# A change to a kernel

A Trainium2 kernel in raw Bass. Each change is traced through the code before it is run; then its result is given, and at the end why.

## The inputs

From the reference program:

~~~python
D_MODEL = 1024
BATCH = 1
SEQ = 1024
DEPTH = 2
DEC_BATCH = 8
DEC_SEQ = 8
PAST_LEN = 4096
PAGE_SIZE = 128
N_META = 16
W_A = D_MODEL // 4
W_B = D_MODEL // 4
W_C = D_MODEL // 2
D_MIX = W_A + W_B + W_C
H_A = 4
BW_A = W_A // H_A
CONV_W = 4
LRU_C = 8.0
HD_B = 64
H_B = W_B // HD_B
LORA_W = 32
LORA_A = 32
GN_EPS = 64e-5
H_C = 8
V_DIM = W_C // H_C
NOPE_DIM = 64
ROPE_DIM = 32
Q_RANK = D_MODEL // 4
KV_RANK = D_MODEL // 4
ROPE_THETA = 10000.0
Q_BLOCK = 128
ATTN_SCALE = (NOPE_DIM + ROPE_DIM) ** -0.5
DN_ALPHA = (2 * DEPTH) ** 0.25
DN_BETA = (8 * DEPTH) ** -0.25
_SEG = (W_A, W_A, W_B, W_B, Q_RANK, KV_RANK, ROPE_DIM, W_C)
D_IN = sum(_SEG)
SPLIT_IDX = tuple(int(i) for i in np.cumsum(_SEG)[:-1])
F32 = jnp.float32
NEG_INF = -1e30
kernel_name = 'hymba_rglru_rwkv7_mla_step'
~~~

The reference program's inputs, by name, type and shape:

~~~text
x_prompt: float32 [1, 1024, 1024]
x_sample: float32 [8, 8, 1024]
cache_ckv: float32 [2, 320, 128, 256]
cache_krope: float32 [2, 320, 128, 32]
state_conv: float32 [2, 8, 3, 256]
state_lru: float32 [2, 8, 256]
state_shift: float32 [2, 8, 256]
state_wkv: float32 [2, 8, 4, 64, 64]
page_table: int32 [8, 32]
meta_tokens: float32 [16, 1024]
w_in: float32 [2, 1024, 2080]
conv_w: float32 [2, 4, 256]
conv_b: float32 [2, 256]
lru_wr: float32 [2, 4, 64, 64]
lru_br: float32 [2, 256]
lru_wi: float32 [2, 4, 64, 64]
lru_bi: float32 [2, 256]
lru_lambda: float32 [2, 256]
rk_mix: float32 [2, 5, 256]
rk_wr: float32 [2, 256, 256]
rk_wk: float32 [2, 256, 256]
rk_wv: float32 [2, 256, 256]
rk_w0: float32 [2, 256]
rk_w1: float32 [2, 256, 32]
rk_w2: float32 [2, 32, 256]
rk_a0: float32 [2, 256]
rk_a1: float32 [2, 256, 32]
rk_a2: float32 [2, 32, 256]
rk_kk: float32 [2, 256]
rk_ka: float32 [2, 256]
rk_rk: float32 [2, 4, 64]
rk_gn_g: float32 [2, 256]
rk_gn_b: float32 [2, 256]
q_norm: float32 [2, 256]
kv_norm: float32 [2, 256]
w_uq: float32 [2, 256, 768]
w_uk: float32 [2, 256, 8, 64]
w_uv: float32 [2, 256, 8, 64]
w_out: float32 [2, 1024, 1024]
ln_g: float32 [2, 1024]
ln_b: float32 [2, 1024]
~~~

## The kernel

This version passes the check below. Parts that the changes do not touch are left out, as marked.

~~~python
from contextlib import ExitStack
import numpy as np
import concourse.bass as bass
from concourse import mybir
F32 = mybir.dt.float32
I32 = mybir.dt.int32
U32 = mybir.dt.uint32
ALU = mybir.AluOpType
ACT = mybir.ActivationFunctionType
AX = mybir.AxisListType.X
P = 128
DEPTH = 2
# ... lines 13 to 16 left out
NB, TS = 8, 8
NS = NB * TS
T = TP + NS
NG = 3
G = T // NG
GP = TP - 2 * G
WA = 256
CW = 4
LRU_C = 8.0
H_B, HD = 4, 64
LORA = 32
GN_EPS = 64e-5
H_C, NOPE, ROPE, VD = 8, 64, 32, 64
R = 256
# ... lines 31 to 35 left out
Z_TILES = ["ua0", "ua1", "kr", "ckv0", "ckv1", "cq0", "cq1", "ub0", "ub1",
# ... lines 37 to 41 left out
CH = 32
RT_P = -(-TP // P)
RT = RT_P + NB * CH // P
RROWS = RT * P
RS0 = RT_P * P
PF = {}
for _n, _w in (("conv_w", 2 * CW), ("conv_b", 2), ("br", 2), ("bi", 2), ("lam", 2), ("mix", 10),
               ("qn", 2), ("kvn", 2)):
    PF[_n] = sum(w for _, w in PF.values()), _w
# ... lines 51 to 54 left out
C_ROPE = C_SQ
C_ROW = C_ROPE + T
C_NEW = C_ROW + RT
C_EPS = C_NEW + NS
C_N = C_EPS + 4
KEYS = 4
def constants():
# ... lines 62 to 76 left out
    inv = np.power(np.float32(10000.0), np.float32(-2.0) * np.arange(half, dtype=np.float32) / np.float32(ROPE))
# ... lines 78 to 92 left out
def carve(work, *shapes):
    at, out = 0, []
    for shape in shapes:
        n = int(np.prod(shape))
        v = work[:, at:at + n]
        at += n
        if len(shape) == 2:
            v = v.rearrange("p (a b) -> p a b", a=shape[0])
        elif len(shape) == 3:
            v = v.rearrange("p (a b c) -> p a b c", a=shape[0], b=shape[1])
        elif len(shape) == 4:
            v = v.rearrange("p (a b c d) -> p a b c d", a=shape[0], b=shape[1], c=shape[2])
        out.append(v)
    assert at <= WORK, at
    return out
def par(m, name, n):
    a = PF[name][0] + n
    return m.pfs[:, a:a + 1]
class Memory:
    pass
def decoder(nc, consts, xT, x_tok, w_z, lru_w, pf, prow, lnrow, sconv, slru, sshift,
# ... lines 114 to 116 left out
    with ctx:
# ... lines 118 to 126 left out
        def sb(name, shape, dt=F32):
            return ctx.enter_context(nc.sbuf_tensor(name, shape, dt))
        m.layer_sems = []
        def sem(name, per_layer=True):
            s = ctx.enter_context(nc.semaphore(name))
            if per_layer:
                m.layer_sems.append(s.num)
            return s
        m.sem = sem
        m.psum = ctx.enter_context(nc.psum_tensor("psum", [P, 8, 512], F32))
        m.bank = [m.psum[:, i, :] for i in range(8)]
        m.const = sb("const_sb", [P, C_N])
        m.mixed = sb("mixed", [P, DK, T])
        m.ub = sb("ub", [P, 2, 1 + RROWS])
# ... lines 141 to 145 left out
        m.pfs = sb("pfs", [P, NPF])
# ... lines 147 to 152 left out
        with nc.Block() as block:
            @block.sync
            def _(sp):
                sp.dma_start(m.const[:, :], m.consts).then_inc(s_const, 16)
# ... lines 157 to 181 left out
def project_block(nc, m):
    sem, layer, const = m.sem, m.layer, m.const
# ... lines 184 to 209 left out
    mixed, ub, ckv, cq, kr = m.mixed, m.ub, m.ckv, m.cq, m.kr
# ... lines 211 to 221 left out
    with nc.Block() as block:
        @block.sync
        def _(sp):
            sp.dma_start(m.pfs[:, :], m.pf[layer]).then_inc(s_par, 16)
# ... lines 226 to 254 left out
        def _(pool):
# ... lines 256 to 258 left out
            for i, x in enumerate((ckv, cq)):
                pool.wait_ge(s_ze, Z_TILES.index(("ckv1", "cq1")[i]) + 1)
                for n in range(NG):
                    if i or n:
                        pool.wait_ge(s_aux, AUX_AT["norm", i] + n)
# ... lines 264 to 273 left out
        def _(pe):
            for job, i in Z_JOBS:
                if job == "z":
# ... lines 277 to 281 left out
                    rows = slice(64, P) if Z_TILES[i] == "kr" else slice(0, P)
# ... lines 283 to 304 left out
        def _(act):
            act.wait_ge(s_par, N_PAR)
            nc.scalar.activation(lam[:, 0, :], m.pfs[:, PF["lam"][0]:PF["lam"][0] + 2], ACT.Abs).then_inc(s_lam, 1)
            act.wait_ge(s_lam, 1)
            nc.scalar.activation(lam[:, 1, :], lam[:, 0, :], ACT.Exp, scale=-1.0).then_inc(s_lam, 1)
            act.wait_ge(s_c8, 1)
            nc.scalar.activation(lam[:, 3, :], lam[:, 2, :], ACT.Ln).then_inc(s_lam, 1)
            for job, i in Z_JOBS:
                name = Z_TILES[i]
                if job == "z":
# ... lines 315 to 317 left out
                    for n in range(NG):
                        src = bank[n][:, 0:G]
# ... lines 320 to 337 left out
                if job == "gate":
                    for n in range(6):
                        act.wait_ge(s_aux, AUX_AT[job, i] + n + 1)
                        nc.scalar.activation((r_sb, i_sb)[n // 3][:, i, span(n % 3)], aux[n % 2][:, 0:G],
                                             ACT.Sigmoid, bias=par(m, ("br", "bi")[n // 3], i)).then_inc(s_auxe, 1)
                if job == "tanh":
                    act.wait_ge(s_c8, 6)
                    act.wait_ge(s_auxe, 12)
                    for b in range(2):
                        nc.scalar.activation(th[:, b, :], r_sb[:, b, :], ACT.Tanh,
                                             scale=c8[:, 1, b:b + 1]).then_inc(s_tanh, 1)
                if job == "exp":
                    act.wait_ge(s_tanh, 2)
                    for b in range(2):
                        nc.scalar.activation(r_sb[:, b, :], r_sb[:, b, :], ACT.Exp,
                                             scale=c8[:, 0, b:b + 1]).then_inc(s_exp, 1)
# ... lines 354 to 357 left out
                if job == "norm":
                    for n in range(NG):
# ... lines 360 to 363 left out
                        nc.scalar.activation(root[:, k % 2, :], aux[(AUX_AT[job, i] + n) % 2][:, 0:G], ACT.Sqrt,
                                             scale=1.0 / R, bias=const[:, C_EPS:C_EPS + 1]).then_inc(s_auxe, 1)
        @block.vector
        def _(dve):
            chain = [0]
            def link(ins):
                chain[0] += 1
                ins.then_inc(s_dve, 1)
                dve.wait_ge(s_dve, chain[0])
            nc.vector.memset(ua[:, :, 0:CX], 0.0)
            dve.wait_ge(s_lam, 2)
            nc.vector.tensor_scalar(lam[:, 2, :], lam[:, 1, :], 1.0, None, ALU.add).then_inc(s_c8, 1)
            dve.wait_ge(s_lam, 3)
            nc.vector.tensor_scalar(lam[:, 4, :], lam[:, 2, :], -1.0, 1e-30, ALU.add, ALU.max).then_inc(s_c8, 1)
# ... lines 378 to 384 left out
            nc.vector.tensor_tensor(lam[:, 7, :], lam[:, 5, :], lam[:, 6, :], ALU.add).then_inc(s_c8, 1)
# ... lines 386 to 404 left out
            nc.vector.tensor_tensor(kr[64:96, :], kr[64:96, :], mixed[64:96, 5, :], ALU.add).then_inc(s_kr, 1)
# ... lines 406 to 411 left out
            def normalise(i):
                x, gain = (ckv, "kvn") if i == 0 else (cq, "qn")
                for n in range(NG):
                    k = NG * i + n
                    dve.wait_ge(s_auxe, AUX_AT["norm", i] + n + 1)
# ... lines 417 to 423 left out
            for b in range(2):
                dve.wait_ge(s_mult, b + 1)
                a, bb = r_sb[:, b, :], i_sb[:, b, :]
# ... lines 427 to 432 left out
                nc.vector.tensor_tensor(smp(bb)[:, :, 0:1], smp(bb)[:, :, 0:1], sl, ALU.add)
                link(nc.vector.memset(first, 0.0))
                link(nc.vector.tensor_tensor_scan(xc[:, b, :], a, bb, 0.0, ALU.mult, ALU.add))
                nc.vector.tensor_copy(hend[:, b, 0:1], xc[:, b, TP - 1:TP])
                nc.vector.tensor_copy(hend[:, b, 1:1 + NB].rearrange("p (s o) -> p s o", o=1),
                                      smp(xc[:, b, :])[:, :, TS - 1:TS]).then_inc(s_h, 1)
            for b in range(2):
# ... lines 440 to 456 stand in the diff
    s_mix = sem("s_mix")
    s_lo1 = sem("s_lo1")
    s_lo1e = sem("s_lo1e")
    s_rkv = sem("s_rkv")
    s_rkve = sem("s_rkve")
    s_lo2 = sem("s_lo2")
    s_lo2e = sem("s_lo2e")
    s_ex = sem("s_ex")
    s_sg = sem("s_sg")
    s_cum = sem("s_cum")
    s_p = sem("s_p2")
    s_ss = sem("s_ss")
    s_rn = sem("s_rn")
    s_km = sem("s_km")
    s_pk = sem("s_pk")
    s_keys = sem("s_keys")
# ... lines 473 to 476 left out
    s_prode = sem("s_prode")
    s_pe = {k: sem("s_pe_" + k) for k in SOLVE}
    s_ev = {k: sem("s_ev_" + k) for k in SOLVE}
    s_z0 = sem("s_z0")
    s_rd = sem("s_rd")
# ... lines 482 to 490 stand in the diff
    s_ofe = sem("s_ofe")
    s_dve = sem("s_dve2")
    s_pool = sem("s_pool2")
# ... lines 494 to 506 stand in the diff
        return x.rearrange("p (o n) -> p o n", o=1).to_broadcast([P, 2, P])
    def heads(x):
        return x.rearrange("p (h j) -> p h j", h=H_B)
    def per_head(x):
        return x.rearrange("p (h o) -> p h o", o=1).to_broadcast([P, H_B, HD])
    def prm(n, k=1):
        return prow[:, n:n + k, :].rearrange("p a b -> p (a b)")
    def head(hf, p):
        return slice((2 * hf + p) * HD, (2 * hf + p + 1) * HD)
    def chunk(t, c):
        return t * (P // CH) + c
    NP_CH = RT_P * P // CH
    def state_in(q):
        return s_run[:, q % 2] if q < NP_CH else s_in[:, q - NP_CH]
    def state_out(q):
        return s_run[:, (q + 1) % 2] if q < NP_CH - 1 else s_out[:, q - NP_CH + 1]
    def run(stages):
        for stage, t, k in RWKV_ORDER:
            if stage in stages:
                stages[stage](t, k)
    with nc.Block() as block:
        @block.sync
        def _(sp):
            for dst, src in ((rkw, m.rk_w), (w1, m.rk_w1), (w2[0:LORA], m.rk_w2), (prow, m.prow), (s_in, m.swkv)):
                sp.dma_start(dst, src[layer]).then_inc(s_ld, 16)
            sp.wait_ge(s_state, RT * P // CH + 1)
            sp.dma_start(m.o_wkv[layer], s_out).then_inc(s_sto, 16)
            sp.wait_ge(s_sto, 16)
        @block.gpsimd
        def _(pool):
            chain = [0]
            def link(ins):
# ... lines 539 to 548 stand in the diff
                link(nc.gpsimd.tensor_tensor(rk, r_sb, km, ALU.mult))
                nc.gpsimd.tensor_tensor(rk, rk, prm(4), ALU.mult)
                nc.gpsimd.tensor_tensor(bh[:, b], bb, dec[:, 3], ALU.mult)
                nc.gpsimd.tensor_tensor(kh[:, b], km, dec[:, 3], ALU.mult)
                nc.gpsimd.tensor_tensor(rt, r_sb, dec[:, 0], ALU.mult).then_inc(s_pk, 1)
            def norm(t, _):
                pool.wait_ge(s_var, t + 1)
# ... lines 556 to 562 stand in the diff
            def proj(t, _):
                pe.wait_ge(s_mix, t + 1)
                if t >= 1:
                    pe.wait_ge(s_fla, t)
                    pe.wait_ge(s_flv, t)
                    pe.wait_ge(s_p, t)
                for i, x in enumerate((1, 4)):
                    for k in range(2):
                        last = nc.tensor.matmul(bank[5][0:LORA, i * P:(i + 1) * P], w1[:, k, i * LORA:(i + 1) * LORA],
                                                xm[:, x, k, :], start=k == 0, stop=k == 1)
# ... lines 573 to 577 left out
                last.then_inc(s_rkv, 1)
            def lora(t, _):
# ... lines 580 to 584 left out
            def decay(t, _):
                pe.wait_ge(s_sg, t + 1)
                pe.wait_ge(s_rkve, t + 1)
# ... lines 588 to 594 left out
            def flip(t, _):
                pe.wait_ge(s_keys, t + 1)
                pe.wait_ge(s_pk, t + 1)
                pe.wait_ge(s_p, t + 1)
                for hf in range(2):
                    for i, x in enumerate((nkt[:, t % 2], rt, bt, kt)):
                        last = nc.tensor.transpose(bank[5 + hf][:, i * P:(i + 1) * P], x[:, hf * P:(hf + 1) * P],
                                                   ident)
                last.then_inc(s_fl, 1)
# ... lines 604 to 611 stand in the diff
                f = fm[:, t % 2, hf]
                for p in range(2):
                    r = slice(64 * p, 64 * p + 64)
                    for i in range(2):
                        last = nc.tensor.matmul(bank[p][:, i * 2 * P:(i + 1) * 2 * P], f[r, (2 + i) * P:(3 + i) * P],
# ... lines 617 to 623 left out
                        last = nc.tensor.matmul(bank[2 + hf][:, p * P:(p + 1) * P], lhs[:, hf, p, :],
                                                rhs[:, hf, p, :], start=True, stop=True)
                    last.then_inc(s_pe[name], 1)
                return stage
            def turn(t, hf):
# ... lines 629 to 640 stand in the diff
                    if zi == 0:
                        pe.wait_ge(s_z0, 2 * t + hf + 1)
                    pe.wait_ge(before, 2 * t + hf + 1)
                    for p in range(2):
                        nc.tensor.transpose(bank[2 + hf][:, p * P:(p + 1) * P], power[:, hf, p, :], ident)
# ... lines 646 to 650 left out
            def inv(t, hf):
                pe.wait_ge(s_ev["n8"], 2 * t + hf + 1)
# ... lines 653 to 655 left out
                last.then_inc(s_pe["inv"], 1)
            def sol(t, hf):
                pe.wait_ge(s_ev["inv"], 2 * t + hf + 1)
# ... lines 659 to 668 left out
            def eys(t, hf):
                pe.wait_ge(s_ev["y"], 2 * t + hf + 1)
                for p in range(2):
                    last = nc.tensor.matmul(out_both(hf, p), net[:, hf, p, :], both(y, hf, p), start=True, stop=True)
                last.then_inc(s_pe["ey"], 1)
            def wus(t, hf):
                pe.wait_ge(s_ev["ey"], 2 * t + hf + 1)
                for p in range(2):
                    last = nc.tensor.matmul(out_both(hf, p), z[:, hf, 3, p * P:(p + 1) * P], both(ey, hf, p),
                                            start=True, stop=True)
                last.then_inc(s_pe["wu"], 1)
            def wts(t, hf):
                pe.wait_ge(s_ev["wu"], 2 * t + hf + 1)
                nc.tensor.transpose(bank[2 + hf][:, 0:P], wu[:, hf, 0, :], ident).then_inc(s_pe["wt"], 1)
            def read(t, c):
# ... lines 684 to 701 stand in the diff
                if q >= 1:
                    pe.wait_ge(s_state, q + 1)
                rows = slice(CH * c, CH * (c + 1))
                for hf in range(2):
                    for p in range(2):
# ... lines 707 to 727 stand in the diff
                 "n2": square("n2", ndt, nd, s_ev["turn"]), "n2t": turn_and_add("n2t", n2, 0, s_ev["n2"]),
                 "n4": square("n4", n2t, n2, s_ev["n2t"]), "n4t": turn_and_add("n4t", n4, 1, s_ev["n4"]),
                 "n8": square("n8", n4t, n4, s_ev["n4t"]), "inv": inv, "y": sol, "ey": eys, "wu": wus, "wt": wts,
                 "read": read, "write": write, "out": out, "gate": gate})
        @block.scalar
        def _(act):
            bank = m.bank
            def proj(t, _):
                act.wait_ge(s_lo1, t + 1)
                nc.scalar.activation(tw[0:LORA, 0, :], bank[5][0:LORA, 0:P], ACT.Tanh)
                nc.scalar.copy(tw[0:LORA, 1, :], bank[5][0:LORA, P:2 * P]).then_inc(s_lo1e, 1)
                act.wait_ge(s_rkv, t + 1)
                if t >= 1:
                    act.wait_ge(s_keys, t)
# ... lines 742 to 758 stand in the diff
            def turn(t, hf):
                act.wait_ge(s_pe["turn"], 2 * t + hf + 1)
                nc.scalar.copy(nd[:, hf].rearrange("p a b -> p (a b)"), bank[2 + hf][:, 0:2 * P])
                nc.scalar.copy(akv[:, hf].rearrange("p a b -> p (a b)"), bank[2 + hf][:, 2 * P:3 * P]) \
                    .then_inc(s_ev["turn"], 1)
            def take(name, to, w=2 * P):
                def stage(t, hf):
                    act.wait_ge(s_pe[name], 2 * t + hf + 1)
# ... lines 767 to 780 stand in the diff
            chain = [0]
            def link(ins):
# ... lines 783 to 799 stand in the diff
            def decay(t, _):
# ... lines 801 to 834 stand in the diff
            def prod(t, hf):
                dve.wait_ge(s_prod, 2 * t + hf + 1)
                ab = m.psum[:, 0:2, 0:P]
                nc.vector.tensor_tensor(ndt[:, hf], ab, halves(sqc(C_MD)), ALU.mult)
# ... lines 839 to 845 stand in the diff
            def turn(t, hf):
                dve.wait_ge(s_prode, 2 * t + hf + 1)
                nc.vector.tensor_tensor(z[:, hf, 0, :].rearrange("p (a n) -> p a n", a=2), ndt[:, hf],
                                        halves(ident), ALU.add).then_inc(s_z0, 1)
            def factor(name, zi, turned, before):
                def stage(t, hf):
# ... lines 852 to 857 left out
                    nc.vector.tensor_tensor(z[:, hf, zi + 1, :], z[:, hf, zi, :], bank[2 + hf][:, at:at + 2 * P],
                                            ALU.add).then_inc(s_ev[name], 1)
                return stage
            def wus(t, hf):
                dve.wait_ge(s_pe["wu"], 2 * t + hf + 1)
                nc.vector.tensor_tensor(wu[:, hf].rearrange("p a b -> p (a b)"), y[:, hf].rearrange("p a b -> p (a b)"),
# ... lines 864 to 870 stand in the diff
                    m.psum[rows, 0:2, 0:P].rearrange("p b (f j) -> p b f j", f=2),
                    wu[rows, :, 1, :].rearrange("p f (b j) -> p b f j", b=2), ALU.add).then_inc(s_u, 1)
            def write(t, c):
                q = chunk(t, c)
# ... lines 875 to 887 stand in the diff
                for h in range(H_B):
# ... lines 889 to 905 stand in the diff
                    nc.vector.tensor_tensor(y_, y_, src[:, :, 0:n], ALU.mult).then_inc(s_ofe, 1)
                else:
                    lo = TP + (t - RT_P) * (P // CH) * TS
                    for k in range(2):
                        y_ = m.mixed[:, 2 + k, lo:lo + P // CH * TS].rearrange("p (s t) -> p s t", t=TS)
                        last = nc.vector.tensor_tensor(
                            y_, y_, src[:, k, :].rearrange("p (s t) -> p s t", t=CH)[:, :, 0:TS], ALU.mult)
# ... lines 913 to 919 stand in the diff
PAIRS = H_C // 2
def prompt_block(nc, m):
    sem, layer, const = m.sem, m.layer, m.const
    s_wt = sem("s_wt")
    s_v = sem("s_v")
# ... lines 925 to 936 left out
    s_p = sem("s_p")
# ... lines 938 to 947 left out
    ident = const[:, 0:P]
# ... lines 949 to 956 left out
    def keys(t):
        lo, n = Q_TILES[t]
        return lo + n
# ... lines 960 to 963 left out
    per_head = sum(n_groups(t) for t in range(n_q))
    def group_at(h, t):
        return h * per_head + sum(n_groups(u) for u in range(t))
    def project(pe, h):
        if h >= 1:
            pe.wait_ge(s_p, n_q * h)
            pe.wait_ge(s_pte, per_head * h)
# ... lines 971 to 987 left out
    def scores(pe, h, t):
# ... lines 989 to 996 left out
        if i >= 2:
            pe.wait_ge(s_p, i - 1)
# ... lines 999 to 1004 left out
    def weigh(pe, h, t):
        i = n_q * h + t
        lo, n = Q_TILES[t]
        pe.wait_ge(s_p, i + 1)
# ... lines 1009 to 1026 left out
    def maxima(dve, link, h, t):
# ... lines 1028 to 1032 left out
        if i >= 2:
            dve.wait_ge(s_p, i - 1)
# ... lines 1035 to 1040 left out
    def finish(dve, link, h, t):
        i = n_q * h + t
        lo, n = Q_TILES[t]
        for g in range(n_groups(t)):
# ... lines 1045 to 1051 left out
            src = m.bank[4 + at % 2][:, 0:c * P].rearrange("p (c n) -> p c n", c=c)
            nc.vector.tensor_copy(dst[0:w, :, 0:n], src[0:w, :, 0:n]).then_inc(s_pte, 1)
        k = len(parts(t))
        if k > 1:
            link(nc.vector.tensor_reduce(sm[0:n, 3:4], rsum[0:n, i % 2, 0:k], AX, ALU.add))
            src = sm[0:n, 3:4]
        else:
            src = rsum[0:n, i % 2, 0:1]
# ... lines 1060 to 1063 left out
    with nc.Block() as block:
# ... lines 1065 to 1097 left out
        def _(act):
            for t, (lo, n) in enumerate(Q_TILES):
                act.wait_ge(s_v, t + 1)
                nc.scalar.copy(val[0:n, t, :], m.bank[6 + t % 2][0:n, :]).then_inc(s_ve, 1)
            for h in range(H_C):
# ... lines 1103 to 1115 left out
                for t in range(n_q):
# ... lines 1117 to 1125 left out
                    last.then_inc(s_p, 1)
# ... lines 1127 to 1129 left out
            def link(ins):
                chain[0] += 1
                ins.then_inc(s_dve, 1)
                dve.wait_ge(s_dve, chain[0])
# ... lines 1134 to 1158 left out
def sample_block(nc, m):
    sem, layer, const = m.sem, m.layer, m.const
# ... lines 1161 to 1191 left out
    ident = const[:, 0:P]
# ... lines 1193 to 1208 left out
        last = nc.tensor.transpose(m.bank[base + 2][:, 0:P], pgr[:, b % 2, g, :], ident)
        last.then_inc(s_kt, 1)
    def scores(pe, b, g):
# ... lines 1212 to 1218 left out
        nc.tensor.matmul(m.bank[6][:, 0:PG * NS], ktr[:, i % 2, :], qrr[:, b, :], start=True, stop=False,
                         skip_group_check=True)
# ... lines 1221 to 1281 left out
    with nc.Block() as block:
# ... lines 1283 to 1334 left out
        def _(act):
            def spread_out(b):
                act.wait_ge(s_mb, b + 1)
                nc.scalar.copy(mbc[:, b % 2, :], m.bank[7][:, 0:NS]).then_inc(s_mbe, 1)
            def probabilities(b):
                act.wait_ge(s_sub, b + 1)
                nc.scalar.activation(st[:, b % 2, :, :], st[:, b % 2, :, :], ACT.Exp, scale=SCALE).then_inc(s_e, 1)
            for i in range(N_G * NB):
# ... lines 1343 to 1348 left out
                nc.scalar.copy(ktr[:, i % 2, :], m.bank[base + 2][:, 0:P]).then_inc(s_ker, 1)
# ... lines 1350 to 1356 left out
        def _(dve):
            chain = [0]
            def link(ins):
                chain[0] += 1
                ins.then_inc(s_dve, 1)
                dve.wait_ge(s_dve, chain[0])
            def by_query(x):
                return x.rearrange("p g q -> p q g")
            def maxima(b):
# ... lines 1366 to 1369 left out
                nc.vector.tensor_tensor(own[0:TS], m.bank[6][0:TS, 0:NS], own[0:TS], ALU.add).then_inc(s_sce, 1)
# ... lines 1371 to 1378 left out
            def subtract(b):
                dve.wait_ge(s_mbe, b + 1)
                nc.vector.tensor_tensor(st[:, b % 2], st[:, b % 2],
                                        mbc[:, b % 2:b % 2 + 1, :].to_broadcast([P, NK, NS]),
                                        ALU.subtract).then_inc(s_sub, 1)
            def sums(b):
                dve.wait_ge(s_e, b + 1)
                nc.vector.tensor_reduce(ssum, by_query(st[:, b % 2]), AX, ALU.add).then_inc(s_sum, 1)
            def latents(b):
                dve.wait_ge(s_ol, b + 1)
                link(nc.vector.reciprocal(linv, m.bank[7][:, 2 * NS:3 * NS]))
                nc.vector.tensor_tensor(olat[:, :, :, q_of(b)], m.bank[7][:, 0:2 * NS]
                                        .rearrange("p (k h t) -> p k h t", k=2, h=H_C),
                                        linv.rearrange("p (o h t) -> p o h t", o=1, h=H_C)
                                        .to_broadcast([P, 2, H_C, TS]), ALU.mult).then_inc(s_ole, 1)
# ... lines 1394 to 1424 left out
def output_block(nc, m):
    sem, layer, const = m.sem, m.layer, m.const
# ... lines 1427 to 1439 left out
    xT, wo, lnr, xin, h, stats, mv = carve(
# ... lines 1441 to 1443 left out
    ident = const[:, 0:P]
# ... lines 1445 to 1449 left out
    with nc.Block() as block:
# ... lines 1451 to 1499 left out
        def _(pool):
            for t, (lo, n) in enumerate(TOK_TILES):
                pool.wait_ge(s_var, t + 1)
                nc.gpsimd.tensor_tensor(mv[0:n, t % 2, 3:4], mv[0:n, t % 2, 2:3],
                                        const[0:n, C_EPS + 1:C_EPS + 2], ALU.pow).then_inc(s_rstd, 1)
# ... lines 1505 to 1510 left out
            def link(ins):
                chain[0] += 1
                ins.then_inc(s_dve, 1)
                dve.wait_ge(s_dve, chain[0])
# ... lines 1515 to 1538 left out
def kernel(**inputs):
# ... lines 1540 to 1550 left out
    def rows(a):
# ... lines 1552 to 1554 left out
    ua, ga, ub, gb, cq, ckv, kr, gc = [_np.arange(a, b) for a, b in zip(seg[:-1], seg[1:])]
    swap = _np.concatenate([_np.arange(ROPE // 2, ROPE), _np.arange(ROPE // 2)])
    cols = _np.concatenate([ua, kr, kr[swap], ckv, cq, ub, ga, gb, gc])
    head = _np.concatenate([_np.arange(NOPE + ROPE), NOPE + swap])
# ... lines 1559 to 1625 left out
~~~

## The check

Each version is built for the chip and then run in the instruction-level simulator with its race detector on. The run must end, and the outputs must be finite and agree with the reference within bounds. A version can fail by a data race, a semaphore race, a deadlock, NaN or inf, wrong values, a read of memory that it has not written, or a refusal by the build. The simulator fills memory that was never written with NaN and refuses most reads of bytes that still belong to an earlier tile. The race detector takes semaphore waits and drains, with what follows from them, as order. Queue order serves between TensorE's matmuls and transposes, except in the row-tile case below; on another engine it does not order a compute instruction's write after an earlier compute instruction's read, whatever the distance. It also counts as data races, when nothing orders them, two engines on one PSUM bank and 32-partition quadrant, reads included; two matmuls from different row tiles of one tiling mode into one bank and quadrant; and two Pool instructions in which different Q7 cores both read or both write the same 16 partitions, the cores being counted from each operand's start partition. A wait on an engine's compute instruction covers its earlier compute instructions. Most reads of SBUF or PSUM bytes last written under another tensor's name are refused, padding included.

## Change 1, to the kernel above

~~~diff
--- before.py
+++ after.py
@@ -440,17 +440,25 @@
                 dve.wait_ge(s_ze, Z_TILES.index("g0") + b + 1)
                 nc.vector.tensor_tensor(mixed[:, b, :], mixed[:, b, :], xc[:, b, :], ALU.mult)
 SOLVE = ["turn", "n2", "n2t", "n4", "n4t", "n8", "inv", "y", "ey", "wu", "wt"]
-BACK = [("prod", 0), ("prod", 1)] + [(s, hf) for s in SOLVE for hf in range(2)] + \
-       [(s, c) for c in range(P // CH) for s in ("read", "write")] + [("out", 0), ("norm", 0), ("gate", 0)]
-FRONT_AFTER = {("prod", 1): "mix", ("turn", 1): "proj", ("n2t", 1): "lora", ("n4t", 1): "decay",
-               ("inv", 1): "keys", ("read", 1): "flip"}
-FRONT = ["mix", "proj", "lora", "decay", "keys", "flip"]
-RWKV_ORDER = [(f, 0, 0) for f in FRONT]
-for _t in range(RT):
-    for _s, _k in BACK:
-        RWKV_ORDER.append((_s, _t, _k))
-        if (_s, _k) in FRONT_AFTER and _t + 1 < RT:
-            RWKV_ORDER.append((FRONT_AFTER[_s, _k], _t + 1, 0))
+BESIDE = {
+    "turn": [("read", -1, 0)],
+    "n2": [("write", -1, 0)],
+    "n2t": [("read", -1, 1), ("lora", 1, 0)],
+    "n4": [("write", -1, 1)],
+    "n4t": [("read", -1, 2), ("decay", 1, 0)],
+    "n8": [("write", -1, 2)],
+    "inv": [("read", -1, 3), ("keys_norm", 1, 0)],
+    "y": [("write", -1, 3), ("out", -1, 0), ("keys_unit", 1, 0)],
+    "ey": [("norm", -1, 0), ("keys_decay", 1, 0)],
+    "wu": [("scale", -1, 0), ("bonus", 1, 0)],
+    "wt": [("mix", 2, 0), ("gate", -1, 0), ("flip", 1, 0)]}
+FRONT = ["mix", "proj", "lora", "decay", "keys_norm", "keys_unit", "keys_decay", "bonus", "flip"]
+RWKV_ORDER = [(f, 0, 0) for f in FRONT] + [("mix", 1, 0)]
+for _t in range(RT + 1):
+    _steps = [("prod", 0, 0), ("proj", 1, 0), ("prod", 0, 1)]
+    for _s in SOLVE:
+        _steps += [(_s, 0, 0), (_s, 0, 1)] + BESIDE[_s]
+    RWKV_ORDER += [(_s, _t + _d, _k) for _s, _d, _k in _steps if 0 <= _t + _d < RT]
 def rwkv_block(nc, m):
     sem, layer, const = m.sem, m.layer, m.const
     s_ld = sem("s_ld2")
@@ -482,9 +490,9 @@
     s_u = sem("s_u")
     s_wr = sem("s_wr")
     s_state = sem("s_state")
-    s_o1 = sem("s_o1")
     s_o2 = sem("s_o2")
     s_var = sem("s_var2")
+    s_cen = sem("s_cen")
     s_gr = sem("s_gr")
     s_on = sem("s_on")
     s_of = sem("s_of")
@@ -494,13 +502,14 @@
     s_sto = sem("s_sto2")
     (rkw, w1, w2, prow, s_in, s_out, s_run, du, xm, tw, r_sb, k_sb, v_sb, wa, sg, logd, dec, kk, sq, ss, bb, km,
      rk, sc4, nkt, bt, kt, rt, bh, kh, bonus, fm, pc, ndt, nd, net, akt, n2, n2t, n4, n4t, n8, z, y, ey, wu, qm,
-     akv, wt, u, o1, ob, stats, mv, on) = carve(
+     akv, wt, u, ob, stats, mv, on) = carve(
         m.work, (2, 3, WA), (2, 2 * LORA), (2, WA), (7, WA), (NB, 2, HD), (1 + NB, 2, HD), (2, 2, HD), (2, P),
-        (5, 2, P), (2, P), (WA,), (WA,), (2, WA), (2 * WA,), (2, WA), (WA,), (4, WA), (WA,), (WA,), (4, 4),
+        (5, 2, P), (2, P), (WA,), (WA,), (3, WA), (2 * WA,), (WA,), (WA,), (4, WA), (WA,), (WA,), (4, 4),
         (WA,), (WA,), (WA,), (2, 4), (2, WA), (WA,), (WA,), (WA,), (2, WA), (2, WA), (2, WA), (2, 2, 4 * P),
-        (2, 2, P // CH), *([(2, 2, P)] * 9), (2, 4, 2 * P), *([(2, 2, P)] * 3), (2, 4, P), (2, 2, HD), (2, P),
-        (2, P), (WA,), (WA,), (4, 6), (4, 4), (WA,))
+        (3, 2, P // CH), *([(2, 2, P)] * 9), (2, 4, 2 * P), *([(2, 2, P)] * 3), (2, 2, 4 * P), (2, 2, HD), (2, P),
+        (2, P), (WA,), (4, 6), (4, 4), (WA,))
     ident = const[:, 0:P]
+    LOGD = 0.5 * float(np.exp(-0.5))
     def sqc(n):
         return const[:, n * P:(n + 1) * P]
     def halves(x):
@@ -539,10 +548,23 @@
                 chain[0] += 1
                 ins.then_inc(s_pool, 1)
                 pool.wait_ge(s_pool, chain[0])
-            def keys(t, _):
+            def mix(t, _):
+                c = t * P
+                now, prev = m.ub[:, :, 1 + c:1 + c + P], m.ub[:, :, c:c + P]
+                if t >= 1:
+                    pool.wait_ge(s_rkv, t)
+                link(nc.gpsimd.tensor_tensor(du, prev, now, ALU.subtract))
+                a = PF["mix"][0]
+                gains = m.pfs[:, a:a + 10].rearrange("p (i k o) -> p i k o", i=5, o=1).to_broadcast([P, 5, 2, P])
+                link(nc.gpsimd.tensor_tensor(xm, du.rearrange("p (o k) n -> p o k n", o=1)
+                                             .to_broadcast([P, 5, 2, P]), gains, ALU.mult))
+                nc.gpsimd.tensor_tensor(xm, xm, now.rearrange("p (o k) n -> p o k n", o=1)
+                                        .to_broadcast([P, 5, 2, P]), ALU.add).then_inc(s_mix, 1)
+            def keys_norm(t, _):
                 pool.wait_ge(s_ss, t + 1)
                 nc.gpsimd.tensor_tensor(ss[:, 1, :], ss[:, 0, :], const[:, C_EPS + 1:C_EPS + 2]
                                         .to_broadcast([P, 4]), ALU.pow).then_inc(s_rn, 1)
+            def keys_decay(t, _):
                 pool.wait_ge(s_km, t + 1)
                 pool.wait_ge(s_p, t + 1)
                 b = t % 2
@@ -556,7 +578,7 @@
                 nc.gpsimd.tensor_tensor(mv[:, :, 3], mv[:, :, 2], const[:, C_EPS + 1:C_EPS + 2]
                                         .to_broadcast([P, 4]), ALU.pow).then_inc(s_gr, 1)
             pool.wait_ge(s_ld, 16 * 5)
-            run({"keys": keys, "norm": norm})
+            run({"mix": mix, "keys_norm": keys_norm, "keys_decay": keys_decay, "norm": norm})
         @block.tensor
         def _(pe):
             bank = m.bank
@@ -604,8 +626,8 @@
             def prod(t, hf):
                 if hf == 0:
                     pe.wait_ge(s_fla, t + 1)
-                    if t >= 1:
-                        pe.wait_ge(s_o1, t)
+                    if t >= 2:
+                        pe.wait_ge(s_ofe, t - 1)
                 else:
                     pe.wait_ge(s_flv, t + 1)
                     pe.wait_ge(s_prode, 2 * t + 1)
@@ -629,12 +651,12 @@
                 n = 2 * t + hf + 1
                 pe.wait_ge(s_prode, n)
                 if t >= 1:
-                    pe.wait_ge(s_on if hf == 0 else s_ofe, t)
+                    pe.wait_ge(s_ev["wt"], 2 * t - 1 + hf)
                 for p in range(2):
                     nc.tensor.transpose(bank[2 + hf][:, p * P:(p + 1) * P], ndt[:, hf, p, :], ident)
                 for p in range(2):
                     last = nc.tensor.matmul(bank[2 + hf][:, 2 * P + p * HD:2 * P + (p + 1) * HD], akt[:, hf, p, :],
-                                            v_sb[:, t % 2, head(hf, p)], start=True, stop=True)
+                                            v_sb[:, t % 3, head(hf, p)], start=True, stop=True)
                 last.then_inc(s_pe["turn"], 1)
             def turn_and_add(name, power, zi, before):
                 def stage(t, hf):
@@ -684,18 +706,21 @@
                 q = chunk(t, c)
                 if c == 0:
                     pe.wait_ge(s_ev["wt"], 2 * t + 2)
-                    pe.wait_ge(s_prode, 2 * t + 2)
-                pe.wait_ge(s_state, q + 1) if q < NP_CH else None
+                    pe.wait_ge(s_prode, 2 * min(t + 2, RT))
+                if q < NP_CH:
+                    pe.wait_ge(s_state, q + 1)
                 rows = slice(CH * c, CH * (c + 1))
                 for hf in range(2):
                     for p in range(2):
                         r = slice(64 * p, 64 * p + 64)
                         nc.tensor.matmul(bank[p][rows, hf * HD:(hf + 1) * HD], wt[r, hf, rows], state_in(q)[r, hf, :],
-                                         start=True, stop=True)
+                                         start=hf == 0, stop=True, skip_group_check=True)
                         last = nc.tensor.matmul(bank[p][rows, P + hf * HD:P + (hf + 1) * HD],
                                                 fm[r, t % 2, hf, P + CH * c:P + CH * (c + 1)],
-                                                state_in(q)[r, hf, :], start=True, stop=True)
-                last.then_inc(s_rd, 1)
+                                                state_in(q)[r, hf, :], start=False, stop=False,
+                                                skip_group_check=True)
+                        if hf == 1:
+                            last.then_inc(s_rd, 1)
             def write(t, c):
                 q = chunk(t, c)
                 pe.wait_ge(s_u, q + 1)
@@ -707,21 +732,25 @@
                         out = bank[4][64 * p:64 * p + 64, hf * HD:(hf + 1) * HD]
                         nc.tensor.matmul(out, bh[rows, t % 2, head(hf, p)], u[rows, hf, p * HD:(p + 1) * HD],
                                          start=True, stop=False)
-                        last = nc.tensor.matmul(out, kh[rows, t % 2, head(hf, p)], v_sb[rows, t % 2, head(hf, p)],
+                        last = nc.tensor.matmul(out, kh[rows, t % 2, head(hf, p)], v_sb[rows, t % 3, head(hf, p)],
                                                 start=False, stop=True)
                 last.then_inc(s_wr, 1)
             def out(t, _):
+                pe.wait_ge(s_u, chunk(t, P // CH - 1) + 1)
                 for hf in range(2):
                     for p in range(2):
-                        o = bank[2][:, head(hf, p)]
-                        nc.tensor.matmul(o, qm[:, hf, 2 * p, :], u[:, hf, p * HD:(p + 1) * HD], start=True, stop=False)
-                        last = nc.tensor.matmul(o, qm[:, hf, 2 * p + 1, :], v_sb[:, t % 2, head(hf, p)],
-                                                start=False, stop=True)
+                        o = bank[p][:, P + hf * HD:P + (hf + 1) * HD]
+                        nc.tensor.matmul(o, qm[:, t % 2, hf, 2 * p * P:(2 * p + 1) * P],
+                                         u[:, hf, p * HD:(p + 1) * HD], start=False, stop=False,
+                                         skip_group_check=True)
+                        last = nc.tensor.matmul(o, qm[:, t % 2, hf, (2 * p + 1) * P:(2 * p + 2) * P],
+                                                v_sb[:, t % 3, head(hf, p)],
+                                                start=False, stop=True, skip_group_check=True)
                 last.then_inc(s_o2, 1)
             def gate(t, _):
                 pe.wait_ge(s_on, t + 1)
                 for k in range(2):
-                    last = nc.tensor.transpose(bank[3][:, k * P:(k + 1) * P], on[:, k * P:(k + 1) * P], ident)
+                    last = nc.tensor.transpose(bank[0][:, k * P:(k + 1) * P], on[:, k * P:(k + 1) * P], ident)
                 last.then_inc(s_of, 1)
             pe.wait_ge(s_ld, 16 * 5)
             run({"proj": proj, "lora": lora, "decay": decay, "flip": flip, "prod": prod, "turn": turn,
@@ -742,17 +771,17 @@
                     act.wait_ge(s_pk, t)
                 nc.scalar.copy(r_sb, bank[6][:, 0:WA])
                 nc.scalar.activation(k_sb, bank[6][:, WA:2 * WA], ACT.Copy, scale=const[:, C_ROW + t:C_ROW + t + 1])
-                nc.scalar.copy(v_sb[:, t % 2], bank[7][:, 0:WA]).then_inc(s_rkve, 1)
+                nc.scalar.copy(v_sb[:, t % 3], bank[7][:, 0:WA]).then_inc(s_rkve, 1)
             def lora(t, _):
                 act.wait_ge(s_lo2e, t + 1)
-                nc.scalar.activation(wa, wa, ACT.Exp, scale=-1.0).then_inc(s_ex, 1)
+                nc.scalar.activation(wa, wa, ACT.Tanh, scale=0.5).then_inc(s_ex, 1)
             def decay(t, _):
                 act.wait_ge(s_cum, t + 1)
                 for i, (src, sign) in enumerate(((bank[6][:, 0:WA], -1.0), (bank[6][:, 0:WA], 1.0),
                                                  (bank[6][:, WA:2 * WA], -1.0), (bank[7][:, 0:WA], -1.0))):
-                    nc.scalar.activation(dec[:, i, :], src, ACT.Exp, scale=sign)
-                nc.scalar.activation(pc[:, t % 2], bank[7][:, WA:WA + 8].rearrange("p (k c) -> p k c", k=2), ACT.Exp,
-                                     scale=-1.0).then_inc(s_p, 1)
+                    nc.scalar.activation(dec[:, i, :], src, ACT.Exp, scale=sign * LOGD)
+                nc.scalar.activation(pc[:, t % 3], bank[7][:, WA:WA + 8].rearrange("p (k c) -> p k c", k=2), ACT.Exp,
+                                     scale=-LOGD).then_inc(s_p, 1)
             def flip(t, _):
                 act.wait_ge(s_fl, t + 1)
                 nc.scalar.copy(fm[:, t % 2, 0, :], bank[5]).then_inc(s_fla, 1)
@@ -767,14 +796,9 @@
                     dst = to[:, hf].rearrange("p a b -> p (a b)") if w > P else to[:, hf]
                     nc.scalar.copy(dst, bank[2 + hf][:, 0:w]).then_inc(s_ev[name], 1)
                 return stage
-            def out(t, _):
-                act.wait_ge(s_rd, chunk(t, P // CH - 1) + 1)
-                act.wait_ge(s_u, chunk(t, P // CH - 1) + 1)
-                nc.scalar.copy(o1.rearrange("p (f b j) -> p b f j", f=2, b=2),
-                               m.psum[:, 0:2, P:2 * P].rearrange("p b (f j) -> p b f j", f=2)).then_inc(s_o1, 1)
             run({"proj": proj, "lora": lora, "decay": decay, "flip": flip, "turn": turn, "n2": take("n2", n2),
                  "n4": take("n4", n4), "n8": take("n8", n8), "y": take("y", y), "ey": take("ey", ey),
-                 "wt": take("wt", wt, P), "out": out})
+                 "wt": take("wt", wt, P)})
         @block.vector
         def _(dve):
             bank = m.bank
@@ -783,17 +807,6 @@
                 chain[0] += 1
                 ins.then_inc(s_dve, 1)
                 dve.wait_ge(s_dve, chain[0])
-            def mix(t, _):
-                c = t * P
-                now, prev = m.ub[:, :, 1 + c:1 + c + P], m.ub[:, :, c:c + P]
-                if t >= 1:
-                    dve.wait_ge(s_rkv, t)
-                link(nc.vector.tensor_tensor(du, prev, now, ALU.subtract))
-                for i in range(5):
-                    for k in range(2):
-                        last = nc.vector.scalar_tensor_tensor(xm[:, i, k, :], du[:, k, :], par(m, "mix", 2 * i + k),
-                                                              now[:, k, :], ALU.mult, ALU.add)
-                last.then_inc(s_mix, 1)
             def lora(t, _):
                 dve.wait_ge(s_lo2, t + 1)
                 nc.vector.tensor_tensor(wa, bank[5], prm(0, 2), ALU.add).then_inc(s_lo2e, 1)
@@ -801,34 +814,39 @@
                 dve.wait_ge(s_ex, t + 1)
                 if t >= 1:
                     dve.wait_ge(s_cum, t)
-                link(nc.vector.tensor_scalar(wa, wa, 1.0, None, ALU.add))
-                link(nc.vector.reciprocal(sg.rearrange("p a b -> p (a b)"), wa))
-                nc.vector.tensor_scalar(logd, sg[:, 0], const[:, C_ROW + t:C_ROW + t + 1], float(np.exp(-0.5)),
-                                        ALU.mult, ALU.mult).then_inc(s_sg, 1)
-            def keys(t, _):
-                b = t % 2
+                nc.vector.tensor_scalar(sg, wa[:, WA:2 * WA], 1.0, 0.5, ALU.add, ALU.mult)
+                nc.vector.tensor_scalar(logd, wa[:, 0:WA], 1.0, const[:, C_ROW + t:C_ROW + t + 1],
+                                        ALU.add, ALU.mult).then_inc(s_sg, 1)
+            def keys_norm(t, _):
                 dve.wait_ge(s_rkve, t + 1)
+                dve.wait_ge(s_sg, t + 1)
                 if t >= 1:
                     dve.wait_ge(s_pk, t)
                     dve.wait_ge(s_fl, t)
                 link(nc.vector.tensor_tensor(kk, k_sb, prm(2), ALU.mult))
+                nc.vector.scalar_tensor_tensor(km, sg, -1.0, prm(3), ALU.add, ALU.mult)
                 link(nc.vector.tensor_tensor(sq, kk, kk, ALU.mult))
+                nc.vector.scalar_tensor_tensor(km, km, 1.0, k_sb, ALU.add, ALU.mult)
                 link(nc.vector.tensor_reduce(ss[:, 2, :], heads(sq), AX, ALU.add))
                 nc.vector.tensor_scalar(ss[:, 0, :], ss[:, 2, :], 1e-24, None, ALU.max).then_inc(s_ss, 1)
-                link(nc.vector.scalar_tensor_tensor(km, sg[:, 1], -1.0, prm(3), ALU.add, ALU.mult))
-                link(nc.vector.scalar_tensor_tensor(km, km, 1.0, k_sb, ALU.add, ALU.mult))
+            def keys_unit(t, _):
                 dve.wait_ge(s_rn, t + 1)
                 link(nc.vector.tensor_tensor(heads(kk), heads(kk), per_head(ss[:, 1, :]), ALU.mult))
-                nc.vector.tensor_tensor(bb, kk, sg[:, 1], ALU.mult).then_inc(s_km, 1)
+                nc.vector.tensor_tensor(bb, kk, sg, ALU.mult).then_inc(s_km, 1)
+            def keys_decay(t, _):
                 dve.wait_ge(s_km, t + 1)
                 dve.wait_ge(s_p, t + 1)
-                nc.vector.scalar_tensor_tensor(nkt[:, b], kk, -1.0, dec[:, 2], ALU.mult, ALU.mult)
+                nc.vector.scalar_tensor_tensor(nkt[:, t % 2], kk, -1.0, dec[:, 2], ALU.mult, ALU.mult)
                 nc.vector.tensor_tensor(bt, bb, dec[:, 1], ALU.mult)
                 nc.vector.tensor_tensor(kt, km, dec[:, 1], ALU.mult)
+            def bonus_(t, _):
                 dve.wait_ge(s_pk, t + 1)
                 link(nc.vector.tensor_reduce(sc4[:, 0, :], heads(rk), AX, ALU.add))
-                nc.vector.tensor_tensor(heads(bonus[:, b]), heads(v_sb[:, b]), per_head(sc4[:, 0, :]),
-                                        ALU.mult).then_inc(s_keys, 1)
+                for h in range(H_B):
+                    last = nc.vector.scalar_tensor_tensor(
+                        heads(bonus[:, t % 2])[:, h], heads(v_sb[:, t % 3])[:, h], sc4[:, 0, h:h + 1],
+                        heads(prm(6))[:, h], ALU.mult, ALU.add)
+                last.then_inc(s_keys, 1)
             def flip(t, _):
                 dve.wait_ge(s_fl, t + 1)
                 nc.vector.tensor_copy(fm[:, t % 2, 1, :], bank[6]).then_inc(s_flv, 1)
@@ -839,7 +857,7 @@
                 nc.vector.tensor_tensor(net[:, hf], ab, halves(sqc(C_ME)), ALU.mult)
                 nc.vector.tensor_tensor(akt[:, hf], m.psum[:, 0:2, 2 * P:3 * P], halves(sqc(C_MS)), ALU.mult)
                 nc.vector.tensor_tensor(
-                    qm[:, hf].rearrange("p (b i) n -> p b i n", b=2),
+                    qm[:, t % 2, hf].rearrange("p (b i n) -> p b i n", b=2, i=2),
                     m.psum[:, 0:2, :].rearrange("p b (i e n) -> p b i e n", i=2, e=2)[:, :, :, 1, :],
                     sqc(C_MI).rearrange("p (a o n) -> p a o n", a=1, o=1).to_broadcast([P, 2, 2, P]),
                     ALU.mult).then_inc(s_prode, 1)
@@ -864,7 +882,7 @@
                                         bank[2 + hf][:, 0:2 * P], ALU.add).then_inc(s_ev["wu"], 1)
             def read(t, c):
                 q = chunk(t, c)
-                dve.wait_ge(s_rd, q + 1)
+                dve.wait_ge(s_rd, 2 * (q + 1))
                 rows = slice(CH * c, CH * (c + 1))
                 nc.vector.tensor_tensor(
                     u[rows].rearrange("p f (b j) -> p b f j", b=2),
@@ -875,13 +893,15 @@
                 dve.wait_ge(s_wr, q + 1)
                 for hf in range(2):
                     last = nc.vector.scalar_tensor_tensor(
-                        state_out(q)[:, hf, :], state_in(q)[:, hf, :], pc[:, t % 2, hf, c:c + 1],
+                        state_out(q)[:, hf, :], state_in(q)[:, hf, :], pc[:, t % 3, hf, c:c + 1],
                         bank[4][:, hf * HD:(hf + 1) * HD], ALU.mult, ALU.add)
                 last.then_inc(s_state, 1)
             def norm(t, _):
-                dve.wait_ge(s_o1, t + 1)
                 dve.wait_ge(s_o2, t + 1)
-                link(nc.vector.tensor_tensor(ob, o1, bank[2][:, 0:WA], ALU.add))
+                if t >= 1:
+                    dve.wait_ge(s_on, t)
+                link(nc.vector.tensor_copy(ob.rearrange("p (f b j) -> p b f j", f=2, b=2),
+                                           m.psum[:, 0:2, P:2 * P].rearrange("p b (f j) -> p b f j", f=2)))
                 for h in range(H_B):
                     last = nc.vector.bn_stats(stats[:, h, :], ob[:, h * HD:(h + 1) * HD])
                 link(last)
@@ -889,17 +909,22 @@
                     last = nc.vector.bn_aggr(mv[:, h, 0:2], stats[:, h, :])
                 link(last)
                 nc.vector.tensor_scalar(mv[:, :, 2], mv[:, :, 1], GN_EPS, None, ALU.add).then_inc(s_var, 1)
-                link(nc.vector.tensor_tensor(heads(ob), heads(ob), per_head(mv[:, :, 0]), ALU.subtract))
+                for h in range(H_B):
+                    last = nc.vector.scalar_tensor_tensor(heads(ob)[:, h], heads(ob)[:, h], mv[:, h, 0:1],
+                                                          heads(prm(5))[:, h], ALU.subtract, ALU.mult)
+                last.then_inc(s_cen, 1)
+            def scale(t, _):
+                dve.wait_ge(s_cen, t + 1)
                 dve.wait_ge(s_gr, t + 1)
-                link(nc.vector.tensor_tensor(heads(ob), heads(ob), per_head(mv[:, :, 3]), ALU.mult))
-                link(nc.vector.tensor_tensor(ob, ob, prm(5), ALU.mult))
-                link(nc.vector.tensor_tensor(ob, ob, prm(6), ALU.add))
                 if t >= 1:
                     dve.wait_ge(s_of, t)
-                nc.vector.tensor_tensor(on, ob, bonus[:, t % 2], ALU.add).then_inc(s_on, 1)
+                for h in range(H_B):
+                    last = nc.vector.scalar_tensor_tensor(heads(on)[:, h], heads(ob)[:, h], mv[:, h, 3:4],
+                                                          heads(bonus[:, t % 2])[:, h], ALU.mult, ALU.add)
+                last.then_inc(s_on, 1)
             def gate(t, _):
                 dve.wait_ge(s_of, t + 1)
-                src = bank[3][:, 0:2 * P].rearrange("p (k n) -> p k n", k=2)
+                src = bank[0][:, 0:2 * P].rearrange("p (k n) -> p k n", k=2)
                 if t < RT_P:
                     n = min(P, TP - t * P)
                     y_ = m.mixed[:, 2:4, t * P:t * P + n]
@@ -913,7 +938,8 @@
                     last.then_inc(s_ofe, 1)
             nc.vector.memset(s_run[:, 0], 0.0).then_inc(s_state, 1)
             dve.wait_ge(s_ld, 16 * 5)
-            run({"mix": mix, "lora": lora, "decay": decay, "keys": keys, "flip": flip, "prod": prod, "turn": turn,
+            run({"lora": lora, "decay": decay, "keys_norm": keys_norm, "keys_unit": keys_unit,
+                 "keys_decay": keys_decay, "bonus": bonus_, "flip": flip, "scale": scale, "prod": prod, "turn": turn,
                  "n2t": factor("n2t", 0, n2t, s_z0), "n4t": factor("n4t", 1, n4t, s_ev["n2t"]), "inv": factor("inv", 2, None, s_ev["n4t"]),
                  "wu": wus, "read": read, "write": write, "norm": norm, "gate": gate})
 Q_TILES = [(t * P, min(P, TP - t * P)) for t in range(RT_P)]
~~~

### Trace

1. The diff, hunk by hunk.
- Schedule: `BACK`/`FRONT_AFTER` become `BESIDE`. In trip t the read, write, out, norm, scale and gate of tile t-1 run beside the solve of tile t, with the front of t+1 and the mix of t+2.
- `s_o1` goes and `s_cen` comes. `v_sb` and `pc` become three deep, `qm` two deep, `sg` one wide; `o1` goes.
- Pool gains `mix`; `keys` splits into `keys_norm`, `keys_unit`, `keys_decay` and `bonus`.
- PE: new waits in `prod`, `turn`, `read` and `out`; `out` accumulates in banks 0/1 at columns P to 2P; `gate` uses bank 0.
- ACT: the sigmoid comes from Tanh, `LOGD` enters the exponents, `out` is removed.
- DVE: `mix` is removed, `s_rd` is counted in twos, `norm` is split with `scale`.

2. Order and deadlock. With RT_P=9, RT is 9+2=11. Trip 0 has prod(0,0), proj(1), prod(0,1), then the solve with no t-1 entries. Trip 11 has only the tile 10 tail. Each engine runs a subsequence of one list, so a hang needs a wait on a later entry. mix(t+2) waits `s_rkv` t+2, from proj(t+1), earlier in the trip. proj(t+1) waits `s_fla` and `s_flv` t+1, from flip(t) of the trip before. scale(t-1) waits `s_of` t-1, from gate(t-2). keys_unit follows the Pool's keys_norm. No wait points forward.

3. Carve. The shapes line up with the names: `wt, u, ob, stats` meet (2,P), (2,P), (WA,), (4,6). Growth is v +256, sg -256, pc +8, qm +1024, o1 -256, so +776 floats, 3104 bytes, and the total is 29272 floats. `WORK` is left out, so the assert cannot be settled here.

4. Banks 0/1. Does prod(t,0) overwrite something unread once `s_o1` is gone? For t=1, turn(0,1) on PE already waited `s_prode` 2, so prod(0,1) is evacuated and no read has run. For t=2, `pe.wait_ge(s_ofe, t - 1)` is 1, gate(0) done on DVE, and norm(0) lies before it. For t=10 it needs 9, gate(8). Each gate gives one increment. Going the other way, read(t-1,0) waits `2 * min(t + 2, RT)` in its own t, which is both prods of the trip; tile 10 waits 22.

5. Written bits. In `read`, `start=hf == 0` on the first matmul of bank p clears the bank on the 32 partitions of `rows`. The three later matmuls with start False meet clear bits and overwrite. The Trainium skill's PSUM page gives the zero region as one bank times the quadrants written, so read(c+1) leaves quadrant c set. `out` then adds to columns P to 2P on four quadrants, all set. Gate's transpose clears bank 0 only after `s_on`, when norm has copied the sum.

6. Row tiles and `s_rd`. p=0 and p=1 are different row tiles, into banks 0 and 1. Each posts its own increment at hf 1. Chunk q brings the total to 2(q+1), what DVE waits for, and read(q+1) comes only after `s_u` on PE. So no other increment can fill the count. `out` waits `s_u` of chunk 3, so DVE is off both banks before it writes all quadrants.

7. Banks 2/3. turn(t,hf) waits `s_ev["wt"]` 2t-1+hf. The last reader of bank 2+hf for t-1 is ACT's wt take, numbered 2t-1 and 2t. This matches, as out and gate have left these banks.

8. Rings. ACT proj(t) writes `v_sb[t%3]` after PE proj(t) in trip t-1. out(t-3) ran in trip t-2, ahead on PE. write(t-2) in trip t-1 uses another slot. `pc` is the same: ACT decay(t) waits `s_cum`, behind `s_sg`, behind DVE's write(t-3,3). `qm[t%2]` is last read by out(t-2), before PE's prod(t), whose `s_prod` DVE awaits. fm[(t+1)%2] is rewritten after PE flip(t+1), behind read(t-1,3). bh/kh of slot t%2 were last read by write(t-2,3); Pool keys_decay waits `s_km`, and DVE saw `s_wr` for that write before keys_unit.

9. DVE writes after reads, which the queue does not order. `bonus[:, t%2]` looks worst: in trip t-1, scale(t-2) reads that slot and bonus(t) follows at once. Between them stands `link(nc.vector.tensor_reduce(sc4[:, 0, :], heads(rk), AX, ALU.add))`, whose wait covers scale. `ob` and mv: norm waits `s_on` t. `on`: scale waits `s_of` t. `sg` at decay(t): `s_ex` follows `s_lo2e`, a DVE instruction after keys_unit(t-1). `kk`, `km`, `bb`: `s_fl` t follows `s_keys` t and `s_pk` t. `km` is rewritten in place after the link on `sq`, which covers the first form. wus(t) waits `s_pe["wu"]`, and PE has passed `s_u` of read(t-1,3), so `wu` is free.

10. Pool mix. Operands are SBUF, [P,5,2,P], three free dims. Links order `du` to `xm` and the multiply to the in-place add. All start at partition 0, so each core keeps its 16. Gains index 2i+k, as `par` did. `s_rkv` t frees `xm`. The Pool norm waits `s_var`, after scale(t-1) read mv column 3.

11. Values. sigmoid(x) is 0.5(1+tanh(x/2)). sg takes `wa[:, WA:2 * WA]` with add 1, times 0.5; logd is (1+tanh) times the row mask, with 0.5·exp(-0.5) moved into `LOGD` on all four dec and pc. `(ob-mean)*prm(5)`, then `*rstd + bonus`, with bonus holding v·score + prm(6), equals the old sum. ob's (f b j) order matches head 2hf+p. `state_in`, the sample chunks from q=36 and the `s_state` 45 store are unchanged.

12. Weighing. No access stays unordered on the printed lines. The riskiest is the accumulation kept in banks 0/1 across read, out, norm, gate and the next prod; `pe.wait_ge(s_ofe, t - 1)` and the `s_u` wait in `out` close it. The unseen `WORK` limit and the partition extent of the written bits are the remaining doubts. The forecast is a pass.

Verdict before the run: it passes the check (chance of passing: 85 in 100).

### Result

The version failed with a data race.

~~~text
PsumBankConflict: PSUM bank conflict (core 0): DVE READ(psum) and the earlier PE WRITE(psum) both use PSUM bank 0, partitions 0-31, and nothing orders them: the earlier instruction is PE instruction #2179 and engine DVE is only synchronized with PE instructions through #2173.
Prior Instruction I-3554 :  PE Matmult out=[dt.float32@psum_set+192:[[4096, 32], [1, 64]]] in=[dt.float32@work_set+4544:[[31800, 64], [1, 64]], dt.float32@work_set+16280:[[31800, 64], [1, 32]]] start_tensor_calc=False stop_tensor_calc=False tile_size=(64, 32) tile_position=(0, 0)  update:S[s_rd]++1
Current Instruction I-5497 : DVE TensorTensor wait:S[s_of]>=10 out=[dt.float32@mixed_set+3248:[[8832, 128], [1, 32]]] in=[dt.float32@mixed_set+3248:[[8832, 128], [1, 32]], dt.float32@psum_set:[[4096, 128], [32, 4], [1, 8]]] op=AluOpType.mult 
~~~

## Trying a fix

DVE's gate read of bank 0, with `s_of` at 10, is tile 9's. The PE write updates `s_rd` from `work_set+4544`: `s_in` begins at 3968, four chunks add 512 and hf 1 adds 64, so it is read(10,0), q 40. Its output starts at 192, P + 64. PE #2173 is gate(9)'s last transpose and #2179 the sixth matmul after it. For earlier tiles prod(t+1,0) waits `s_ofe` t before read(t,0); trip 11 has no prod, and `2 * min(t + 2, RT)` gives 22, reached before gate(9). Moving gate to `bank[0][:, k * P:(k + 1) * P]` set this off. A repair that keeps the bank choice must hold read(t,0) behind DVE's gate(t-1). The wait belongs in `read`, the first writer, keeping the bank choice and overlap.

~~~diff
--- before.py
+++ after.py
@@ -708,4 +708,6 @@
                     pe.wait_ge(s_ev["wt"], 2 * t + 2)
                     pe.wait_ge(s_prode, 2 * min(t + 2, RT))
+                    if t >= 1:
+                        pe.wait_ge(s_ofe, t)
                 if q < NP_CH:
                     pe.wait_ge(s_state, q + 1)
~~~

For tile 10 the wait asks for `s_ofe` 10, posted after gate(9) has read bank 0, and so covers all of PE's read(10,0). For tiles 1 to 9 prod(t+1,0) already supplies it. Gate(t-1) stands one trip before read(t,0), so no wait points forward, and no space is added. In trip 11 the later steps have their own waits: `s_u`, `s_o2`, `s_on`, `s_of`. What remains is a second fault in that tail or in left-out lines. Chance of passing: 88 in 100.

The patched version passed the check.

The run confirms the cure: DVE's gate(9) and PE's read(10,0) are now ordered, and nothing that the first fault hid showed up. It was not run on a chip. For tiles 1 to 9 the new wait repeats what prod(t+1,0) already asks, so new order comes only at tile 10, where read(10,0) no longer overlaps gate(9). No other printed place needs mending.

## Why change 1 failed

By the rules of the check, a TensorE write and a VectorE read of one PSUM bank and quadrant need an order. Before the change gate used `bank[3]`, which read never touched. On a chip, the Trainium skill's PSUM page has such a pair, when the two meet in time, raise `PSUM_COLLISION` with wrong reads; the matmuls also overwrite columns 0 to 255 on those partitions, from which gate may still be reading.

The trace in hindsight. Step 4 went wrong. It asked whether prod overwrites a bank still being read, and counted as far as "For t=10 it needs 9, gate(8)". For the other direction it accepted "tile 10 waits 22" without asking what 22 orders against gate(9). It treated the prod evacuations as enough.

In trips 2 to 10 the order for read came from the prod one tile ahead, through `pe.wait_ge(s_ofe, t - 1)`. The filter `if 0 <= _t + _d < RT` drops prod(11), and `min(t + 2, RT)` deals with that same edge for `s_prode` alone. Step 2 had even written that trip 11 has only the tail of tile 10.

Step 12 repeats the error: it says that no access stays unordered, and names `pe.wait_ge(s_ofe, t - 1)`, with the `s_u` wait in `out`, as closing the whole chain. Other counts hold on a recheck: the carve total of 29272 floats, the growth of 776, `s_rd` in twos and q=36 for the first sample chunk. The patched version keeps all of them.

To carry over. When a software pipeline moves a buffer's reader and lets a later stage's wait protect an earlier stage, run the last trip, where that later stage does not exist, and list for each bank its last reader and the wait that covers it.
